# A change to a kernel

A Trainium2 kernel in Tile. Each change is traced through the code before it is run; then its result is given, and at the end why.

## The inputs

From the reference program:

~~~python
D_MODEL = 1024
BATCH = 1
SEQ = 512
DEPTH = 1
MEM_LEN = 256
MIX_WIDTH = 768
N_BRANCHES = 3
RNN_BLOCKS = 8
RNN_BLOCK = MIX_WIDTH // RNN_BLOCKS
RNN_CONV = 4
LRU_C = 8.0
GLA_HEADS = 4
GLA_DK = MIX_WIDTH // 2 // GLA_HEADS
GLA_DV = MIX_WIDTH // GLA_HEADS
GLA_LOW_RANK = 16
GLA_NORMALIZER = 16.0
GLA_CHUNK = 64
MEM_HEADS = 4
MEM_HEAD_DIM = MIX_WIDTH // MEM_HEADS
D_FF = 3 * D_MODEL
FFN_CONV = 3
EPS = 1e-6
IN_SPLITS = (MIX_WIDTH, GLA_HEADS * GLA_DK, GLA_HEADS * GLA_DK, GLA_HEADS * GLA_DV,
             GLA_HEADS * GLA_DV, GLA_LOW_RANK, MEM_HEADS * MEM_HEAD_DIM, N_BRANCHES * D_MODEL)
N_IN = sum(IN_SPLITS)
kernel_name = "hybrid_rglru_gla_memxattn_convffn"
~~~

The reference program's inputs, by name, type and shape:

~~~text
x: float32 [1, 512, 1024]
mem: float32 [1, 256, 1024]
norm_mix: float32 [1, 1024]
w_in: float32 [1, 1024, 6928]
rnn_conv_w: float32 [1, 4, 768]
rnn_conv_b: float32 [1, 768]
rg_w_a: float32 [1, 8, 96, 96]
rg_b_a: float32 [1, 8, 96]
rg_w_x: float32 [1, 8, 96, 96]
rg_b_x: float32 [1, 8, 96]
rg_lambda: float32 [1, 768]
gla_w_decay: float32 [1, 16, 384]
gla_b_decay: float32 [1, 384]
gla_norm: float32 [1, 768]
mem_norm: float32 [1, 1024]
w_mem_kv: float32 [1, 1024, 1536]
w_branch: float32 [1, 3, 768, 1024]
w_out: float32 [1, 1024, 1024]
norm_ffn: float32 [1, 1024]
w_up: float32 [1, 1024, 6144]
ffn_conv_w: float32 [1, 3, 6144]
ffn_conv_b: float32 [1, 6144]
w_down: float32 [1, 3072, 1024]
final_norm: float32 [1024]
~~~

## The kernel

This version passes the check below. Parts that the changes do not touch are left out, as marked.

~~~python
from contextlib import ExitStack
import concourse.bass as bass
import concourse.tile as tile
from concourse import mybir
from concourse._compat import with_exitstack
from concourse.masks import make_identity
F32 = mybir.dt.float32
F32R = mybir.dt.float32r
BF16 = mybir.dt.bfloat16
I32 = mybir.dt.int32
U8 = mybir.dt.uint8
AF = mybir.ActivationFunctionType
ALU = mybir.AluOpType
AX = mybir.AxisListType
PSUM = bass.MemoryType.PSUM
P = 128
D = 1024
KD = D // P
S = 512
NT = S // P
MEM = 256
NMT = MEM // P
MIX = 768
NM = MIX // P
H = 4
DK = 96
DV = 192
CH = 64
LOW = 16
FF = 3072
NF = FF // P
EPS = 1e-6
LRU_C = 8.0
NSLOT = 53
NWB = 3
AHEAD = 2
BRANCHES = (2, 0, 1)
NRAW = 4
HT = S // 2
NWARM = 9
C_GMIX = 0
C_CONVW, C_CONVB, C_BA, C_BX, C_LAM = 8, 40, 48, 56, 64
C_BDEC, C_GNORM, C_FCW, C_FCB = 72, 76, 82, 226
C_GMEM = 274
NPAR = 282
NB = 8
HALF = D // 2
@with_exitstack
def trunk(ctx: ExitStack, tc: tile.TileContext, x, xT, mem, memT, par, wdecay, wch, wv, wg, wmk,
          wmv, wrg, wbr, wout, wup, wdown, wdown2, gffn, gfin, out):
    nc = tc.nc
    pool = lambda name, bufs, **kw: ctx.enter_context(tc.tile_pool(name=name, bufs=bufs, **kw))
    const = pool("const", 1)
    wpool = pool("wpool", NWB)
    hpool = pool("hpool", 1)
    apool = pool("apool", NSLOT)
    small = pool("small", 4)
    psm = pool("psm", 5, space=PSUM)
    pss = pool("pss", 3, space=PSUM)
    uid = [0]
    def nm(s):
        uid[0] += 1
        return f"{s}_{uid[0]}"
    def fslot(shape=(P, S)):
        return apool.tile(list(shape), F32, tag="s", name=nm("f"))
    def rslot(shape=(P, S)):
        return apool.tile(list(shape), F32R, tag="s", name=nm("r"))
    def mslot(dt=F32, shape=(P, S)):
        return hpool.tile(list(shape), dt, tag="m", name=nm("m"), bufs=8)
    def bank(shape=(P, S)):
        return psm.tile(list(shape), F32, tag="mm", name=nm("mm"))
    def sbank(shape=(P, S)):
        return pss.tile(list(shape), F32, tag="sm", name=nm("sm"))
    def stat(n, p=P):
        return small.tile([p, n], F32, tag=f"st{n}", name=nm("st"), bufs=12)
    def split(hi, lo, src, eng=None):
        nc.scalar.activation(hi, src, AF.Copy)
        (eng or nc.vector).tensor_tensor(out=lo, in0=src, in1=hi.bitcast(F32), op=ALU.subtract)
    def mm3(ps, terms, first=True, last=True, more=False):
        seq = [p for a, b, c, d in terms for p in ((a, c), (a, d))] + [(b, c) for a, b, c, d in terms]
        for i, (l, r) in enumerate(seq):
            nc.tensor.matmul(ps, lhsT=l, rhs=r, start=first and i == 0,
                             stop=last and i == len(seq) - 1, skip_group_check=more)
# ... lines 84 to 95 left out
    def meansq(src, acc, width):
        junk = small.tile([P, src.shape[-1]], BF16, tag="junk", name=nm("junk"), bufs=2)
        nc.scalar.activation(junk, src, AF.Square, scale=width ** -0.5, accum_out=acc)
# ... lines 99 to 101 left out
    def unit(dram, n, fn, parts=1):
        w = {}
        i = sum(1 for k, *_ in prog if k == "unit")
        def ready():
            w["w"] = fetch(dram, n, parts)
            for h in behind.get(i, ()):
                h()
        prog.append(("unit", [(AHEAD, ready)], lambda: fn(w["w"])))
    def made_unit(pre, fn):
        prog.append(("unit", pre, fn))
    def step(fn):
        prog.append(("step", [], fn))
    def weave(units, steps, lead=0):
        done, m = 0, max(1, len(units) - lead)
        for i, u in enumerate(units):
            unit(*u)
            upto = len(steps) * max(0, i + 1 - lead) // m
            for s in steps[done:upto]:
                step(s)
            done = max(done, upto)
        for s in steps[done:]:
            step(s)
    def fetch(dram, n, parts):
        p = dram.shape[0]
        raw = wpool.tile([p, n], F32, tag="raw", name=nm("raw"), bufs=NRAW)
        loads.append(nc.sync.dma_start(raw, dram))
        if parts in (1, 3):
            hi = wpool.tile([p, n], F32R, tag="whi", name=nm("whi"))
            lo = wpool.tile([p, n], F32R, tag="wlo", name=nm("wlo"))
# ... lines 131 to 137 left out
        def w(j, m):
            q, r = divmod(j, m // 2)
            return tuple(a[:, r * n // m:(r + 1) * n // m] for a in ts[q])
# ... lines 141 to 144 left out
        for v, (_, pre, _) in enumerate(units):
# ... lines 146 to 154 left out
    HB = D // 2
    prm = const.tile([P, NPAR], F32, name="prm")
    nc.sync.dma_start(prm[:, :KD], par[:, :KD])
    ident = const.tile([P, P], F32, name="ident")
    make_identity(nc, ident)
    ones = const.tile([P, P], F32, name="ones")
    nc.gpsimd.memset(ones, 1.0)
    warm = const.tile([P, P], F32, name="warm")
    nc.vector.memset(warm, 0.0)
    nc.scalar.activation(stat(1), warm[:, 0:1], AF.Exp)
    ps = sbank((P, P))
    for _ in range(NWARM):
        nc.tensor.matmul(ps, lhsT=warm, rhs=warm, start=True, stop=True)
    def col(c, p=P):
        return prm[:p, c:c + 1]
    def add_square(acc, a):
        sq = fslot(a.shape)
        nc.scalar.activation(sq, a, AF.Square, scale=D ** -0.5)
        if acc is not None:
            nc.vector.tensor_tensor(out=sq, in0=sq, in1=acc, op=ALU.add)
        return sq
    def mean_square(acc, n):
        ps, v = sbank((P, n)), stat(n)
        for t in range(n):
            nc.tensor.matmul(ps[:, t:t + 1], lhsT=acc[:, t * P:(t + 1) * P], rhs=ones[:, 0:1], start=True, stop=True)
        nc.vector.tensor_scalar(out=v, in0=ps, scalar1=EPS, scalar2=None, op0=ALU.add)
        return v
    def row_bcast(rstd, n):
        rb = sbank((P, n * P))
        for t in range(n):
            dg = small.tile([P, P], F32, tag="dg", name=nm("dg"), bufs=2)
            nc.vector.tensor_scalar(out=dg, in0=ident, scalar1=rstd[:, t:t + 1], scalar2=None, op0=ALU.mult)
            nc.tensor.matmul(rb[:, t * P:(t + 1) * P], lhsT=ones, rhs=dg, start=True, stop=True)
        o = fslot((P, n * P))
        nc.scalar.activation(o, rb, AF.Copy)
        return o
    def channel_major(w, ks, rhs, lo=0, hi=S, ps=None):
        ps = bank() if ps is None else ps
        mm3(ps[:, lo:hi], [w(k, ks) + tuple(r[:, lo:hi] for r in rhs(k)) for k in range(ks)])
        return ps
    def token_units(dram, n, lhs, nt, evac, nk=4):
        pst = []
        def fn(i, w):
            if i == 0:
                pst.extend(bank((P, n)) for _ in range(nt))
            for t in range(nt):
                mm3(pst[t], [(*lhs(2 * i + j, t), *w(j, 2)) for j in range(2)], i == 0, i == nk - 1)
                if i == nk - 1:
                    evac(t, pst[t])
        return [(dram[i], 2 * n, lambda w, i=i: fn(i, w)) for i in range(nk)]
    def token_held(dram, n, lhs, nt, evac, between=None, nk=4):
        ws = []
        def fn(i, w):
            ws.append(w)
            if i < nk - 1:
                return
            for t in range(nt):
                ps = bank((P, n))
                for c in range(nk):
                    mm3(ps, [(*lhs(2 * c + j, t), *ws[c](j, 2)) for j in range(2)], c == 0, c == nk - 1)
                    if c == 0 and t >= 2 and between is not None:
                        between(t - 2)
                evac(t, ps)
        return [(dram[i], 2 * n, lambda w, i=i: fn(i, w), 2) for i in range(nk)]
    def seven(src, n, np, lhs, pre, read, far=AHEAD):
        raw, w, banks = {}, {}, {}
        def load(q, p):
            raw[q, p] = [fslot((P, n)) for _ in range(2)]
            for j in range(2):
                loads.append(nc.sync.dma_start(raw[q, p][j], src(q, p)[:, j, :]))
        def add(to, q, p):
            for j in range(2):
                nc.gpsimd.dma_start(raw[to, p][j], src(q, p)[:, j, :], accum_op=ALU.add)
        def direct(q, p):
            raw[q, p] = wpool.tile([P, 2, n], F32, tag="raw", name=nm("raw"), bufs=NRAW)
            loads.append(nc.sync.dma_start(raw[q, p], src(q, p)))
        def ready(key, q, p):
            hi = wpool.tile([P, 2, n], F32R, tag="whi", name=nm("whi"))
            lo = wpool.tile([P, 2, n], F32R, tag="wlo", name=nm("wlo"))
            if isinstance(raw[q, p], list):
                for j in range(2):
                    split(hi[:, j, :], lo[:, j, :], raw[q, p][j])
            else:
                split(hi, lo, raw.pop((q, p)))
            w[key, p] = hi, lo
        def run(key, p):
            ws = w.pop((key, p))
            b = key[0]
            for i in range(2):
                if key[1] == "1" and p == 0:
                    banks[b, i] = bank((P, n))
                mm3(banks[b, i], [(*lhs(key, p, j, i), ws[0][:, j, :], ws[1][:, j, :]) for j in range(2)],
                    key[1] == "1" and p == 0, p == np - 1, key[1] != "1")
                if p == np - 1:
                    read(key, i, banks[b, i])
        steps = {
            "a1": ("B11", [(6, lambda p: load("B11", p))]),
            "a2": ("B21", [(far, lambda p: direct("B21", p))]),
            "c1": ("B11", [(6, lambda p: add("B11", "B12", p))]),
            "c2": ("B22", [(far, lambda p: direct("B22", p))]),
            "b1": ("B11", [(6, lambda p: add("B11", "B22", p))]),
            "b2": ("B12", [(10, lambda p: load("B12", p)), (7, lambda p: add("B12", "B22", p))]),
            "b3": ("B11", [(6, lambda p: add("B11", "B21", p))]),
        }
        us = []
        for key, (q, before) in steps.items():
            for p in range(np):
                us.append(([(m, lambda f=f, p=p: f(p)) for m, f in before] +
                           [(AHEAD, lambda key=key, q=q, p=p: ready(key, q, p))] +
                           [(m, lambda f=f, p=p: f(p)) for m, f in pre.get(key, ())],
                           lambda key=key, p=p: run(key, p)))
        return us
    def blend(us, fast, steps=()):
        for i, u in enumerate(us):
            unit(*u)
            for l, f in ((fast, lambda v: made_unit(*v)), (steps, step)):
                for v in l[len(l) * i // len(us):len(l) * (i + 1) // len(us)]:
                    f(v)
    hh = hpool.tile([P, KD, S], F32R, name="hh", tag="hh")
    hl = hpool.tile([P, KD, S], F32R, name="hl", tag="hl")
    xs = {"T": [mslot() for _ in range(KD)], "r": []}
    def x_split(ks):
        for k in ks:
            r, g, src = (rslot(), rslot()), col(C_GMIX + k), xs["T"][k]
            nc.scalar.activation(r[0], src, AF.Copy, scale=g)
            nc.vector.scalar_tensor_tensor(out=r[1], in0=src, scalar=g, in1=r[0].bitcast(F32),
                                           op0=ALU.mult, op1=ALU.subtract)
            xs["r"].append(r)
    def x_squares(ks):
        for k in ks:
            xs["acc"] = add_square(xs.get("acc"), xs["T"][k])
    def x_rstd():
        xs["rstd"] = r = rsqrt(mean_square(xs.pop("acc"), NT))
        xs["sc"], xs["nsc"] = (const.tile([P, NT], F32, name=n) for n in ("xsc", "xnsc"))
        nc.vector.tensor_scalar(out=xs["sc"], in0=r, scalar1=DV ** -0.5, scalar2=None, op0=ALU.mult)
        nc.vector.tensor_scalar(out=xs["nsc"], in0=r, scalar1=-DV ** -0.5, scalar2=None, op0=ALU.mult)
    def x_bcast():
        xs["rb"] = row_bcast(xs["rstd"], NT)
    def x_norm(k):
        f = xs["T"][k]
        nc.vector.scalar_tensor_tensor(out=f, in0=f, scalar=col(C_GMIX + k), in1=xs["rb"], op0=ALU.mult, op1=ALU.mult)
        split(hh[:, k, :], hl[:, k, :], f)
    mq = []
    def queries(ps):
        r = (rslot(), rslot())
        split(*r, ps)
        mq.append(r)
    def start():
        raw = [wpool.tile([P, D], F32, tag="raw", name=nm("raw"), bufs=NRAW) for _ in range(2)]
        whi, wlo = ([wpool.tile([P, D], F32R, tag=t, name=nm(t)) for _ in range(2)] for t in ("whi", "wlo"))
# ... lines 305 to 317 left out
        ps = [bank(), bank()]
# ... lines 319 to 332 left out
    weave(qu[1:2], [x_rstd])
    weave(qu[2:3], [lambda: mem_load(1), x_bcast])
    weave(qu[3:], xn[:2])
    mT = []
    mst = {}
    def mem_load(i):
        raw = wpool.tile([P, 4, MEM], F32, tag="raw", name=nm("raw"), bufs=NRAW)
        nc.sync.dma_start(raw, memT[:, 4 * i:4 * i + 4, :])
        def use():
            for j in range(4):
                r, g = rslot((P, 2, MEM)), col(C_GMEM + 4 * i + j)
                nc.scalar.activation(r[:, 0, :], raw[:, j, :], AF.Copy, scale=g)
                nc.vector.scalar_tensor_tensor(out=r[:, 1, :], in0=raw[:, j, :], scalar=g,
                                               in1=r[:, 0, :].bitcast(F32), op0=ALU.mult, op1=ALU.subtract)
                mT.append(r)
            for j in (0, 2):
                mst["acc"] = add_square(mst.get("acc"), raw[:, j:j + 2, :])
        use()
    def mem_rstd():
        with tc.high_priority():
            mem_rsqrt(mst.pop("acc"))
    def mem_rsqrt(acc):
        nc.vector.tensor_tensor(out=acc[:, 0, :], in0=acc[:, 0, :], in1=acc[:, 1, :], op=ALU.add)
        mst["r"] = rsqrt(mean_square(acc[:, 0, :], NMT))
    def mem_bcast():
        mst["rb"] = row_bcast(mst["r"], NMT)
    mk = []
    pending = []
    def key_unit(i):
        def fn(w):
            ps = bank((P, MEM))
            mm3(ps, [(*w(k, KD), mT[k][:, 0, :], mT[k][:, 1, :]) for k in range(KD)])
            pending.append((i, ps))
            while i >= 3 and pending:
                keys(*pending.pop(0))
        return wmk[i], D, fn
    def keys(i, ps):
        f = fslot((P, MEM))
        nc.vector.tensor_tensor(out=f, in0=ps, in1=mst["rb"], op=ALU.mult)
        halves = (slice(0, 64), slice(64, P)) if i % 3 == 1 else (slice(0, P),)
        for hf, rows in enumerate(halves):
            r = rslot((P, 2, MEM))
            if len(halves) == 2:
                nc.vector.memset(r[halves[1 - hf]].bitcast(F32), 0.0)
            split(r[rows, 0, :], r[rows, 1, :], f[rows])
            mk.append(r)
    mvp = []
    def mem_values():
        mvp.extend([[[mslot(F32R, (P, 2, 256)) for j in range(2)] for pr in range(2)] for t in range(NMT)])
        for t in range(NMT):
            for pr in range(2):
                for j in range(2):
                    nc.gpsimd.memset(mvp[t][pr][j][:, 0, DV:].bitcast(F32), 0.0)
    def value_units(pr):
        def evac(t, ps):
            hi, lo = (m[:, :, 0:DV] for m in mvp[t][pr])
            src, g = ps.rearrange("p (a b) -> p a b", a=2), mst["r"][:, t:t + 1]
            nc.scalar.activation(hi, src, AF.Copy, scale=g)
            nc.vector.scalar_tensor_tensor(out=lo, in0=src, scalar=g, in1=hi.bitcast(F32),
                                           op0=ALU.mult, op1=ALU.subtract)
        return token_units(wmv[pr], 2 * DV, lambda k, t: tuple(mT[k][:, j, t * P:(t + 1) * P] for j in range(2)),
                           NMT, evac)
    behind[2] = [lambda: mem_load(0)]
    vu = value_units(0) + value_units(1)
    step(mem_rstd)
    ku = [key_unit(i) for i in range(NM)]
    weave(ku[:3], xn[2:4])
    step(mem_bcast)
    weave(ku[3:], xn[4:6])
    weave(vu[:2], xn[6:] + [mem_values])
    weave(vu[2:], [])
    hT = lambda k, t: (hh[:, k, t * P:(t + 1) * P], hl[:, k, t * P:(t + 1) * P])
    def proj_in(i, evac):
        return wch[i], D, lambda w: evac(channel_major(w, KD, lambda k: (hh[:, k, :], hl[:, k, :])))
    xr = [None] * NB
    def conv(src, b):
        f = fslot((DK, S))
        nc.scalar.activation(f, src, AF.Identity, scale=col(C_CONVW + 24 + b, DK), bias=col(C_CONVB + b, DK))
        for j in (2, 1, 0):
            n = 3 - j
            nc.vector.scalar_tensor_tensor(out=f[:, n:], in0=src[:, :S - n], scalar=col(C_CONVW + 8 * j + b, DK),
                                           in1=f[:, n:], op0=ALU.mult, op1=ALU.add)
        xr[b] = f
    qs, ks, zr = [], [], []
    dpool = pool("spill", 1, space=bass.MemoryType.DRAM)
    qk = [dpool.tile([DK, S], F32, tag=f"qk{i}", name=nm("qk")) for i in range(2 * H)]
    def piece(ps, i):
        b, r = divmod(i, 3)
        if r == 0:
            zr.append(fslot((DK, S)))
        nc.scalar.activation(zr[b][32 * r:32 * r + 32, :], ps[DK:P], AF.Copy)
        if r == 2:
            conv(zr[b], 4 + b)
    def rnn_evac(ps, i):
        conv(ps[:DK], i)
        piece(ps, i)
    def qk_evac(ps, i):
        f = fslot()
        nc.scalar.activation(f[:DK], ps[:DK], AF.Copy, scale=DK ** -0.5 if i < 4 else 1.0)
        nc.gpsimd.dma_start(qk[i], f[:DK])
        piece(ps, 4 + i)
    oc = []
    def attention(pr):
# ... lines 436 to 455 left out
        def flip(j):
            for mt in range(NMT):
                pt = sbank()
                for t in range(NT):
                    nc.tensor.transpose(pt[:, t * P:(t + 1) * P], probs[t][:, j, mt * P:(mt + 1) * P], ident)
                PT[j][mt] = (rslot(), rslot())
                split(*PT[j][mt], pt)
        def values(i):
            ps = sbank()
            mm3(ps, [(*(m.rearrange("p a b -> p (a b)")[:, c:c + P] for m in mvp[mt][pr]), *PT[j][mt])
                     for c, j in (((0, 0),), ((128, 0), (192, 1)), ((320, 1),))[i] for mt in range(NMT)])
            r = (rslot(), rslot())
            split(*r, ps)
            oc.append(r)
        return [lambda t=t: scores(t) for t in range(NT)] + [lambda j=j: flip(j) for j in range(2)] + \
            [lambda i=i: values(i) for i in range(3)]
    weave([proj_in(6 + i, lambda ps, i=i: rnn_evac(ps, i)) for i in range(4)] +
          [proj_in(10 + i, lambda ps, i=i: qk_evac(ps, i)) for i in range(8)],
          attention(0) + attention(1))
    merged = []
    mr = []
    def branch(n, acts, d, gt=None):
        g = [gt]
        def gate(ps):
            g[0] = fslot()
            nc.scalar.activation(g[0], ps, AF.Sigmoid)
        def proj(w):
            pp = channel_major(w, NM, lambda k: acts[k])
            if n == BRANCHES[0]:
                merged.append(mslot())
                nc.vector.tensor_tensor(out=merged[d], in0=pp, in1=g[0], op=ALU.mult)
                return
            nc.vector.tensor_tensor(out=g[0], in0=pp, in1=g[0], op=ALU.mult)
            nc.vector.tensor_tensor(out=merged[d], in0=merged[d], in1=g[0], op=ALU.add)
            if n == BRANCHES[2]:
                r = (rslot(), rslot())
                split(*r, merged[d])
                mr.append(r)
        return [proj_in(18 + 8 * n + d, gate), (wbr[n, d], MIX, proj)]
    lsc, nsc = const.tile([P, NB], F32, name="lsc"), const.tile([P, NB], F32, name="nsc")
    def lru_rate():
# ... lines 497 to 511 left out
        nc.vector.tensor_scalar(out=nsc, in0=lsc, scalar1=-1.0, scalar2=None, op0=ALU.mult)
    oa = []
    lru = {}
    def lru_split(b):
        lru["x", b] = (rslot((DK, S)), rslot((DK, S)))
        split(*lru["x", b], xr[b])
    def lru_weights(g):
        return wrg[g], 8 * DK, lambda w: lru.__setitem__(("w", g), w), 2
    def lru_gates(b):
        w = lru["w", b // 4]
        for kind in range(2):
            ps = bank((DK, S))
            mm3(ps, [(*w(4 * kind + b % 4, 8), *lru["x", b])])
            lru[kind, b] = f = fslot((DK, S))
            nc.scalar.activation(f, ps, AF.Sigmoid, bias=col((C_BA, C_BX)[kind] + b, DK))
        del lru["x", b]
    def lru_decay(g):
        bs = range(4 * g, 4 * g + 4)
        for b in bs:
            lru["aw", b] = fslot((DK, S)), fslot((DK, S))
            nc.scalar.activation(lru["aw", b][0], lru[0, b], AF.Exp, scale=lsc[:DK, b:b + 1])
        for b in bs:
            r = lru[0, b]
            lru["last"] = nc.scalar.activation(r, r, AF.Tanh, scale=nsc[:DK, b:b + 1])
    def lru_square(b):
        a, w = lru["aw", b]
        nc.vector.tensor_tensor(out=w, in0=a, in1=a, op=ALU.mult)
        nc.vector.scalar_tensor_tensor(out=w, in0=w, scalar=1.0, in1=lru.pop((0, b)), op0=ALU.add, op1=ALU.mult)
    def lru_root(g):
        with tc.issue_after(lru["last"].ins):
            for i in range(4):
                w = lru["aw", 4 * g + i][1]
                nc.scalar.activation(w, w, AF.Sqrt)
    of = []
    def lru_scan(b):
        a, w = lru.pop(("aw", b))
        gi = lru.pop((1, b))
        nc.vector.tensor_tensor(out=gi, in0=gi, in1=xr[b], op=ALU.mult)
        nc.vector.tensor_tensor(out=w, in0=w, in1=gi, op=ALU.mult)
        if b < 4:
            of.append(fslot())
            gi = of[b][:DK]
        nc.vector.tensor_tensor_scan(out=gi, data0=a, data1=w, initial=0.0, op0=ALU.mult, op1=ALU.add)
        if b < 4:
            return
        for r in range(3):
            i = 3 * (b - 4) + r
            t, o = (i, DK) if i < 4 else (i // 4 + 3, 32 * (i % 4))
            if t >= 4 and o == 0:
                of.append(fslot())
            nc.scalar.activation(of[t][o:o + 32, :], gi[32 * r:32 * r + 32, :], AF.Copy)
            if o == DK:
                rr = (rslot(), rslot())
                split(*rr, of[t])
                oa.append(rr)
    each = lambda fn, bs: [lambda b=b: fn(b) for b in bs]
    lo, hi = range(4), range(4, 8)
    b2 = [u for d in range(KD) for u in branch(2, oc, d)]
    for s in each(lru_split, lo):
        step(s)
    step(lru_rate)
    weave([lru_weights(0)] + b2[:4], each(lru_gates, lo), 1)
    step(lambda: lru_decay(0))
    weave([lru_weights(1)] + b2[4:8], each(lru_square, lo) + [lambda: lru_root(0)] + each(lru_split, hi))
    weave(b2[8:12], [s for p in zip(each(lru_scan, lo), each(lru_gates, hi)) for s in p])
    step(lambda: lru_decay(1))
    weave(b2[12:], each(lru_square, hi) + [lambda: lru_root(1)] + each(lru_scan, hi))
    HP = 2 * DV
    flat2 = lambda a: a.rearrange("p a b -> p (a b)")
    gla = {}
    vt = [[None, None] for _ in range(NT)]
    sg = [[None, None] for _ in range(NT)]
    chm = const.tile([DK, S], F32, name="chm")
    nc.gpsimd.memset(chm, 1.0)
    nc.gpsimd.memset(chm.rearrange("p (n c) -> p n c", c=P)[:, :, 0:1], 0.0)
    mki = const.tile([P, NT, P], U8, name="mki")
    def causal():
        msk = fslot((P, NT, P))
        nc.gpsimd.memset(msk, 1.0)
        nc.gpsimd.affine_select(out=msk, in_=msk, compare_op=ALU.is_ge, fill=0.0, base=0, pattern=[[0, NT], [1, P]],
                                channel_multiplier=-1)
        nc.vector.tensor_copy(mki, msk)
    hsum = {}
    def h_quarter(r, c, p):
        f = hsum["f", r, c, p] = fslot((P, 2, HT))
        a, b = (v[:, 4 * c - 4 + 2 * p:4 * c - 2 + 2 * p, (r - 1) * HT:r * HT].bitcast(F32) for v in (hh, hl))
        nc.vector.tensor_tensor(out=f, in0=a, in1=b, op=ALU.add)
        return f
    def h_ready(key, p, a):
        hsum[key, p] = rslot((P, 2, HT)), rslot((P, 2, HT))
        split(*hsum[key, p], a)
    def h_sum1(p):
        a, b = h_quarter(2, 1, p), h_quarter(2, 2, p)
        nc.vector.tensor_tensor(out=b, in0=a, in1=b, op=ALU.subtract)
        h_ready("c1", p, b)
    def h_sum4(p):
        tt = nc.vector.tensor_tensor
        a, b, s3, s1 = h_quarter(1, 1, p), h_quarter(1, 2, p), hsum["f", 2, 1, p], hsum["f", 2, 2, p]
        tt(out=s3, in0=a, in1=s3, op=ALU.subtract)
        tt(out=a, in0=s1, in1=a, op=ALU.subtract)
        tt(out=b, in0=b, in1=a, op=ALU.add)
        h_ready("c2", p, b)
    def h_sum23(p):
        h_ready("b1", p, hsum["f", 1, 1, p])
        h_ready("b2", p, hsum["f", 2, 1, p])
    def h_lhs(key, p, j, i):
        tk = slice(i * P, (i + 1) * P)
        if (key, p) in hsum:
            return tuple(a[:, j, tk] for a in hsum[key, p])
        k = 2 * p + j + (4 if key in ("a2", "b3") else 0)
        t = 2 + i if key == "b3" else i
        return hh[:, k, t * P:(t + 1) * P], hl[:, k, t * P:(t + 1) * P]
    def v_read(key, i, ps):
        tt = nc.vector.tensor_tensor
        z = ps[:, :HP]
        if key == "a1":
            if i == 0:
                gla["zd"] = fslot((P, NT, LOW))
            gla["k", i] = fslot((P, HP + LOW))
            nc.scalar.activation(gla["k", i], ps, AF.Copy)
        elif key == "a2":
            vt[i][0] = fslot((P, 2, DV))
            nc.scalar.activation(flat2(vt[i][0]), z, AF.Copy)
            nc.vector.tensor_copy(gla["zd"][:, i, :], ps[:, HP:])
        elif key in ("c1", "c2"):
            t = i + 2 if key == "c1" else i
            vt[t][1] = fslot((P, 2, DV))
            tt(out=flat2(vt[t][1]), in0=z, in1=gla["k", i][:, :HP], op=ALU.subtract)
        elif key in ("b1", "b2"):
            d = flat2(vt[i if key == "b1" else i + 2][1])
            tt(out=d, in0=d, in1=z, op=ALU.subtract)
        else:
            vt[2 + i][0] = fslot((P, 2, DV))
            k = gla.pop(("k", i))
            tt(out=flat2(vt[2 + i][0]), in0=k[:, :HP], in1=z, op=ALU.add)
            tt(out=gla["zd"][:, 2 + i, :], in0=k[:, HP:], in1=ps[:, HP:], op=ALU.add)
    def silu(t, hp, z):
        s = fslot((P, 2, DV))
        nc.scalar.activation(flat2(s), z, AF.Sigmoid)
        nc.vector.tensor_tensor(out=flat2(s), in0=flat2(s), in1=z, op=ALU.mult)
        sg[t][hp] = s
    def g_read(key, i, z):
        tt = nc.vector.tensor_tensor
        if key == "a1":
            gla["g", i] = fslot((P, HP))
            nc.scalar.activation(gla["g", i], z, AF.Copy)
        elif key == "a2":
            silu(i, 0, z)
        elif key in ("c1", "c2"):
            d = gla["g", key, i] = fslot((P, HP))
            tt(out=d, in0=z, in1=gla["g", i], op=ALU.subtract)
        elif key in ("b1", "b2"):
            d = gla.pop(("g", "c2" if key == "b1" else "c1", i))
            tt(out=d, in0=d, in1=z, op=ALU.subtract)
            silu(i if key == "b1" else i + 2, 1, d)
        else:
            d = gla.pop(("g", i))
            tt(out=d, in0=d, in1=z, op=ALU.add)
            silu(i + 2, 0, d)
    def v_fast():
        return seven(lambda q, p: wv[p, int(q[1]) - 1, int(q[2]) - 1], HP + LOW, 2, h_lhs,
                     {"c1": [(4, h_sum1)], "c2": [(5, h_sum4)], "b1": [(4, h_sum23)]}, v_read, 4)
    def g_fast():
        return seven(lambda q, p: wg[p, int(q[1]) - 1, int(q[2]) - 1], HP, 2, h_lhs, {}, g_read, 4)
    def decay_in():
        wy = fslot((LOW, H, DK))
        nc.sync.dma_start(wy, wdecay)
        pz = sbank((LOW, S))
        for t in range(NT):
            nc.tensor.transpose(pz[:, t * P:(t + 1) * P], gla["zd"][:, t, :], ident)
        zd, wyr = (rslot((LOW, S)), rslot((LOW, S))), (rslot((LOW, H, DK)), rslot((LOW, H, DK)))
        split(*zd, pz)
        split(*wyr, wy)
        gla["z"] = zd, wyr
    ea, gc = [], []
    def qk_back():
        for i in range(2 * H):
            f = fslot()
            nc.gpsimd.dma_start(f[:DK], qk[i])
            (qs if i < 4 else ks).append(f)
    def decay_logit(h):
        zd, wyr = gla["z"]
        ps = sbank((DK, S))
        mm3(ps, [(wyr[0][:, h, :], wyr[1][:, h, :], zd[0], zd[1])])
        b = col(C_BDEC + h, DK)
        f, m = fslot((DK, S)), fslot((DK, S))
        nc.scalar.activation(f, ps, AF.Abs, bias=b)
        nc.vector.tensor_scalar(out=m, in0=ps, scalar1=b, scalar2=0.0, op0=ALU.add, op1=ALU.min)
        ea.append(f)
        gc.append(m)
    def decay_log():
        for h in range(H):
            last = nc.scalar.activation(ea[h], ea[h], AF.Exp, scale=-1.0)
        with tc.issue_after(last.ins):
            for h in range(H):
                gla["last"] = nc.scalar.activation(ea[h], ea[h], AF.Ln, bias=1.0)
    IG = 1.0 / 16.0
    dec = const.tile([DK, H, NT], F32, name="dec")
    qi = []
    def decay_apply(h):
        by_chunk = lambda a: a.rearrange("p (n c) -> p n c", c=P)
        at = lambda a, i: by_chunk(a)[:, :, i:i + 1].broadcast_to([DK, NT, P])
        nc.vector.tensor_tensor(out=gc[h], in0=gc[h], in1=ea[h], op=ALU.subtract)
        g = ea[h]
        nc.vector.tensor_tensor_scan(out=g, data0=chm, data1=gc[h], initial=0.0, op0=ALU.mult, op1=ALU.add)
        nc.vector.tensor_tensor(out=by_chunk(gc[h]), in0=at(g, P - 1), in1=by_chunk(g), op=ALU.subtract)
        m, e, q2 = fslot((DK, S)), fslot((DK, S)), fslot((DK, S))
        nc.vector.tensor_tensor(out=by_chunk(m), in0=by_chunk(g), in1=at(g, CH - 1), op=ALU.subtract)
        with tc.issue_after(gla["last"].ins):
            nc.scalar.activation(gc[h], gc[h], AF.Exp, scale=IG)
            nc.scalar.activation(q2, g, AF.Exp, scale=IG)
            nc.scalar.activation(e, m, AF.Exp, scale=IG)
            nc.scalar.activation(m, m, AF.Exp, scale=-IG)
        nc.vector.tensor_tensor(out=gc[h], in0=gc[h], in1=ks[h][:DK], op=ALU.mult)
        nc.vector.tensor_copy(dec[:, h, :], by_chunk(q2)[:, :, P - 1])
        nc.vector.tensor_tensor(out=q2, in0=q2, in1=qs[h][:DK], op=ALU.mult)
        qi.append(q2)
        nc.vector.tensor_tensor(out=qs[h][:DK], in0=qs[h][:DK], in1=e, op=ALU.mult)
        nc.vector.tensor_tensor(out=ks[h][:DK], in0=ks[h][:DK], in1=m, op=ALU.mult)
    kt = []
    def k_end(t):
        ps = sbank((P, H, DK))
        for h in range(H):
            nc.tensor.transpose(ps[:, h, :], gc[h][:, t * P:(t + 1) * P], ident[:DK, :DK])
        kt.append(fslot((P, H, DK)))
        nc.scalar.activation(kt[t], ps, AF.Copy)
    sT = []
    def intra(h):
        ps = sbank((P, NT, P))
        for t in range(NT):
            tk = slice(t * P, (t + 1) * P)
            nc.tensor.matmul(ps[:, t, :], lhsT=ks[h][:DK, tk], rhs=qs[h][:DK, tk], start=True, stop=True)
        f = fslot((P, NT, P))
        nc.gpsimd.memset(f, 0.0)
        nc.vector.copy_predicated(f, mki, ps)
        sT.append(f)
    states = [[None] * NT for _ in range(2)]
    def state(n, hp):
        st = states[hp][n + 1] = fslot((DK, 2, DV))
        ps = sbank((DK, 2, DV))
        for j in range(2):
            nc.tensor.matmul(ps[:, j, :], lhsT=kt[n][:, 2 * hp + j, :], rhs=vt[n][hp][:, j, :],
                             start=True, stop=True)
        if n == 0:
            nc.vector.tensor_copy(st, ps)
            return
        for j in range(2):
            nc.vector.scalar_tensor_tensor(out=st[:, j, :], in0=states[hp][n][:, j, :],
                                           scalar=dec[:, 2 * hp + j, n:n + 1], in1=ps[:, j, :],
                                           op0=ALU.mult, op1=ALU.add)
    def gla_out(t, hp):
        ps = sbank((P, 2, DV))
        for j in range(2):
            h = 2 * hp + j
            nc.tensor.matmul(ps[:, j, :], lhsT=sT[h][:, t, :], rhs=vt[t][hp][:, j, :], start=True, stop=t == 0)
            if t:
                nc.tensor.matmul(ps[:, j, :], lhsT=qi[h][:, t * P:(t + 1) * P], rhs=states[hp][t][:, j, :],
                                 start=False, stop=True)
        o = fslot((P, 2, DV))
        nc.vector.tensor_copy(o, ps)
        if t == 0:
            gla["ss", hp] = stat(2 * NT)
        for j in range(2):
            meansq(o[:, j, :], gla["ss", hp][:, 2 * t + j:2 * t + j + 1], DV)
        gla["o", t, hp] = o
    def gla_norm(hp):
        tot = stat(2 * NT)
        nc.vector.tensor_scalar(out=tot, in0=gla["ss", hp], scalar1=EPS, scalar2=None, op0=ALU.add)
        y = rsqrt(tot)
        for t in range(NT):
            o = gla.pop(("o", t, hp))
            for j in range(2):
                g = sg[t][hp][:, j, :]
                nc.vector.scalar_tensor_tensor(out=g, in0=o[:, j, :], scalar=y[:, 2 * t + j:2 * t + j + 1], in1=g,
                                               op0=ALU.mult, op1=ALU.mult)
    ob = []
    def gla_flip(m):
        pt = sbank()
        for t in range(NT):
            nc.tensor.transpose(pt[:, t * P:(t + 1) * P], flat2(sg[t][m // 3])[:, (m % 3) * P:(m % 3 + 1) * P], ident)
        hi, lo = rslot(), rslot()
        gn = col(C_GNORM + m)
        nc.scalar.activation(hi, pt, AF.Copy, scale=gn)
        nc.vector.scalar_tensor_tensor(out=lo, in0=pt, scalar=gn, in1=hi.bitcast(F32), op0=ALU.mult, op1=ALU.subtract)
        ob.append((hi, lo))
    step(causal)
    b0 = [u for d in range(KD) for u in branch(0, oa, d)]
    gates = {}
    def hold(d):
        def evac(ps):
            gates[d] = fslot()
            nc.scalar.activation(gates[d], ps, AF.Sigmoid)
        return proj_in(18 + 8 + d, evac)
    held = [hold(d) for d in range(KD)]
    b0 = b0[0:3:2] + [b0[i] for i in range(16) if i not in (0, 2)]
    blend(b0[:7], v_fast() + g_fast())
    weave(b0[7:] + held[:2], [decay_in, qk_back] + [lambda h=h: decay_logit(h) for h in range(H)] + [decay_log] +
          [lambda h=h: decay_apply(h) for h in range(H)])
    tiles = range(NT)
    for u, steps in zip(held[2:], (
            each(k_end, tiles) + each(intra, range(H)),
            [lambda n=n, hp=hp: state(n, hp) for n in range(2) for hp in range(2)],
            [lambda hp=hp: state(2, hp) for hp in range(2)] + [lambda t=t: gla_out(t, 0) for t in tiles],
            [lambda: gla_norm(0)] + [lambda t=t: gla_out(t, 1) for t in tiles],
            each(gla_flip, range(3)) + [lambda: gla_norm(1)],
            each(gla_flip, range(3, 6)))):
        weave([u], steps)
    for d in range(KD):
        def late(w, d=d):
            branch(1, ob, d, gates.pop(d))[1][2](w)
        weave([(wbr[1, d], MIX, late)], [])
    x2 = [[None, None] for _ in range(NT)]
    def residual(j):
        for t in range(NT):
            x2[t][j] = mslot()
            nc.sync.dma_start(x2[t][j], x[t * P:(t + 1) * P, j * HB:(j + 1) * HB])
    gb = {}
    def gain_rows(src):
        for j in range(2):
            gb[j] = fslot()
            with tc.issue_after(loads[-1].ins):
                nc.sync.dma_start(gb[j], src[:, j * HB:(j + 1) * HB])
    msq = {}
    def down_units(wd, acts, after, between=None, left=None, nk=4):
        def evac(t, ps, c):
            nc.vector.tensor_tensor(out=x2[t][c], in0=x2[t][c], in1=ps, op=ALU.add)
            if c == 0:
                msq[t] = stat(2)
            meansq(x2[t][c], msq[t][:, c:c + 1], D)
            if c == 1:
                after(t)
            elif left is not None:
                left(t)
        lhs = lambda k, t: tuple(a[:, t * P:(t + 1) * P] for a in acts[k])
        add = lambda c: lambda t, ps: evac(t, ps, c)
        return token_units(wd[0], HB, lhs, NT, add(0), nk) + token_held(wd[1], HB, lhs, NT, add(1), between, nk)
    def rstd(t):
        tot, ss = stat(1), msq.pop(t)
        nc.vector.scalar_tensor_tensor(out=tot, in0=ss[:, 0:1], scalar=EPS, in1=ss[:, 1:2], op0=ALU.add, op1=ALU.add)
        return rsqrt(tot)
    def normed(t, j, y):
        xn = fslot()
        nc.vector.scalar_tensor_tensor(out=xn, in0=x2[t][j], scalar=y, in1=gb[j],
                                       op0=ALU.mult, op1=ALU.mult)
        return xn
    h2 = {}
    def norm2(t):
        y = rstd(t)
        h2["xn", t] = [normed(t, j, y) for j in range(2)]
    def norm2_flip(t):
        if t == 0:
            h2["h"] = hpool.tile([P, KD, S], F32R, name="h2h", tag="hh")
            h2["l"] = hpool.tile([P, KD, S], F32R, name="h2l", tag="hl")
        xn = h2.pop(("xn", t))
        for g in range(2):
            pt = sbank((P, 4, P))
            for k in range(4):
                nc.tensor.transpose(pt[:, k, :], xn[g][:, k * P:(k + 1) * P], ident)
            split(*(h2[a][:, 4 * g:4 * g + 4, t * P:(t + 1) * P] for a in "hl"), pt)
    step(lambda: gain_rows(gffn))
    wo = down_units(wout, mr, norm2, norm2_flip)
    step(lambda: residual(0))
    weave(wo[:4], [])
    step(lambda: residual(1))
    weave(wo[4:], [])
    h2k = lambda k: (h2["h"][:, k, :], h2["l"][:, k, :])
    def up_evac(ps, f):
        a = fslot()
        nc.scalar.activation(a, ps, AF.Identity, scale=col(C_FCW + 96 + f), bias=col(C_FCB + f))
        for j in (1, 2):
            nc.vector.scalar_tensor_tensor(out=a[:, j:], in0=ps[:, :S - j], scalar=col(C_FCW + 48 * (2 - j) + f),
                                           in1=a[:, j:], op0=ALU.mult, op1=ALU.add)
        return a
    uph = {}
    def up_done(ps, i, half, keep):
        uph[half] = up_evac(ps, NF * half + i)
        if half:
            a, b = uph[0], uph[1]
            nc.scalar.activation(a, a, AF.Gelu_apprx_tanh)
            nc.vector.tensor_tensor(out=a, in0=a, in1=b, op=ALU.mult)
            keep(a)
    def up_units(tiles, keep, early=0):
        us = []
        first = []
        for n in range(2 * len(tiles)):
            i, half = tiles[n // 2], n % 2
            if n < early:
                def fn(w, n=n):
                    first.append((w, channel_major(w, KD, h2k, 0, S // 2)))
                    if n != 1:
                        norm2_flip(2 + n // 2)
                    if n == early - 1:
                        for m, (v, ps) in enumerate(first):
                            channel_major(v, KD, h2k, S // 2, S, ps)
                            up_done(ps, tiles[m // 2], m % 2, keep)
                us.append((wup[NF * half + i], D, fn, 2))
            else:
                us.append((wup[NF * half + i], D,
                           lambda w, i=i, half=half: up_done(channel_major(w, KD, h2k), i, half, keep)))
        return us
    kept = {}
    def down_fast(at, np, acts, first, last):
        a_in, a_sp = {}, {}
        def sums(p):
            A = {}
            for j in range(2):
                ev, od = acts[2 * (2 * p + j)], acts[2 * (2 * p + j) + 1]
                for r in range(2):
                    A[1 + r, 1, j], A[1 + r, 2, j] = ev[:, r * HT:(r + 1) * HT], od[:, r * HT:(r + 1) * HT]
            s1, s2 = fslot((P, 2, HT)), fslot((P, 2, HT))
            tt = nc.vector.tensor_tensor
            for j in range(2):
# ... lines 924 to 926 left out
            both = lambda r, c: [A[r, c, j] for j in range(2)]
            a_in.update({("a1", p): both(1, 1), ("a2", p): both(1, 2), ("c1", p): s1, ("b1", p): s2,
                         ("b2", p): both(2, 1), ("b3", p): both(2, 2)})
        def sum4(p):
            a_in["c2", p] = a_in["a1", p]
            for j in range(2):
                nc.vector.tensor_tensor(out=a_in["a1", p][j], in0=a_in["a2", p][j], in1=a_in["b1", p][:, j, :],
                                        op=ALU.add)
        def act_ready(key, p):
            hi, lo = rslot((P, 2, HT)), rslot((P, 2, HT))
            a = a_in[key, p]
            if isinstance(a, list):
                for j in range(2):
                    split(hi[:, j, :], lo[:, j, :], a[j])
            else:
                split(hi, lo, a)
            a_sp[key, p] = hi, lo
        def put(t, c, src, op=ALU.add):
            nc.vector.tensor_tensor(out=x2[t][c], in0=x2[t][c], in1=src, op=op)
        def read(key, i, ps):
            if key == "a1":
                if first:
                    kept[i] = fslot()
                    nc.scalar.activation(kept[i], ps, AF.Copy)
                else:
                    nc.vector.tensor_tensor(out=kept[i], in0=kept[i], in1=ps, op=ALU.add)
                if not last:
                    return
                f = kept[i]
                put(2 + i, 0, f)
                put(i, 1, f, ALU.subtract)
                put(2 + i, 1, f, ALU.subtract)
            else:
                put(*{"a2": (i, 0, ps), "c1": (2 + i, 1, ps), "c2": (i, 1, ps), "b1": (i, 1, ps, ALU.subtract),
                      "b2": (2 + i, 1, ps, ALU.subtract), "b3": (2 + i, 0, ps)}[key])
        pre = {k: [(2, lambda p, k=k: act_ready(k, p))] for k in ("a2", "c1", "b1", "b2", "b3")}
        pre["a1"] = [(3, sums), (1, lambda p: act_ready("a1", p))]
        pre["c2"] = [(3, sum4), (2, lambda p: act_ready("c2", p))]
        return seven(lambda q, p: wdown[at + p, int(q[1]) - 1, int(q[2]) - 1], HB, np,
                     lambda key, p, j, i: tuple(a[:, j, i * P:(i + 1) * P] for a in a_sp[key, p]), pre, read)
    def final_left(t):
        b = stat(1)
        nc.vector.tensor_scalar(out=b, in0=msq[t][:, 0:1], scalar1=EPS, scalar2=None, op0=ALU.add)
        xg = fslot()
        nc.gpsimd.tensor_tensor(out=xg, in0=x2[t][0], in1=gb[0], op=ALU.mult)
        lefts[t] = b, xg
    lefts = {}
    def final(t):
        b, xl = lefts.pop(t)
        ss = msq.pop(t)
        root, h, y, u = stat(1), stat(1), stat(1), stat(1)
        nc.scalar.activation(root, ss[:, 1:2], AF.Sqrt, bias=b)
# ... lines 979 to 986 left out
        nc.sync.dma_start(out[t * P:(t + 1) * P, HB:], xr)
        nc.scalar.activation(xl, xl, AF.Copy, scale=y)
        nc.scalar.dma_start(out[t * P:(t + 1) * P, :HB], xl)
    acts = [[] for _ in range(3)]
    def halves(a):
        r = (rslot(), rslot())
        split(*r, a)
        acts[2].append(r)
    weave(up_units(range(12), acts[0].append, 3), [])
    blend(up_units(range(12, 20), acts[1].append), down_fast(0, 3, acts[0], True, False))
    blend(up_units(range(20, NF), halves), down_fast(3, 2, acts[1], False, True))
    step(lambda: gain_rows(gfin))
    weave(down_units(wdown2, acts[2], final, None, final_left, 2), [])
    emit()
def _layouts(np, v):
    f = {k: np.asarray(a, dtype=np.float32) for k, a in v.items()}
    x, mem = f["x"][0], f["mem"][0]
    def rows(a):
        return a.reshape(a.shape[0] // P, P, a.shape[1]).transpose(1, 0, 2)
    def chan(a):
        n = a.shape[1] // P
        return rows(a).reshape(P, -1, n, P).transpose(2, 0, 1, 3).reshape(n, P, -1)
    def tok(a, c):
        n = a.shape[1] // c
        return rows(a).reshape(P, 4, 2, n, c).transpose(3, 1, 0, 2, 4).reshape(n, 4, P, 2 * c)
    def quarters(a):
        c = a.shape[1] // 2
        return a.reshape(2, 2, 2, P, 2, c).transpose(1, 0, 4, 3, 2, 5)
    def cols(a):
        return a.reshape(-1, P).T
# ... lines 1017 to 1020 left out
    mixed = [*(rnn[:, i * DK:(i + 1) * DK] for i in range(4)), *(a[:, i * DK:(i + 1) * DK] for a in (q, k) for i in range(4))]
    ext = [c for a, p in zip(mixed, pieces) for c in (a, rnn[:, p])]
    wch = chan(np.concatenate([mq, *ext, gate], axis=1))
    def blocks(a):
        return a.reshape(NB, DK).T
    wa, wx = f["rg_w_a"][0], f["rg_w_x"][0]
    wrg = np.stack([np.concatenate([*wa[4 * g:4 * g + 4], *wx[4 * g:4 * g + 4]], axis=1) for g in range(2)])
    wbr = [f["w_branch"][0, n] for n in range(3)]
    rows0 = np.concatenate([*(np.r_[i * DK:(i + 1) * DK, pieces[i]] for i in range(4)), np.r_[512:768]])
    wbr[0] = wbr[0][rows0]
    par = np.zeros((P, NPAR), np.float32)
    for j in range(4):
# ... lines 1033 to 1035 left out
    par[:DK, C_BDEC:C_BDEC + 4] = f["gla_b_decay"][0].reshape(H, DK).T
    par[:, C_GNORM:C_GNORM + 6] = cols(f["gla_norm"][0])
    for j in range(3):
        par[:, C_FCW + 48 * j:C_FCW + 48 * j + 48] = cols(f["ffn_conv_w"][0, j])
# ... lines 1040 to 1044 left out
    return {
        "x": x, "xT": rows(x.T), "mem": mem, "memT": rows(mem.T), "par": par,
        "wdecay": f["gla_w_decay"][0].reshape(LOW, H, DK),
        "wch": wch, "wv": quarters(np.concatenate([vv[:, :384], dec, vv[:, 384:], np.zeros_like(dec)], axis=1)), "wg": quarters(gg),
        "wmk": chan(kv[:, :MIX]), "wmv": tok(kv[:, MIX:], 384),
        "wrg": wrg, "wbr": np.stack([chan(a) for a in wbr]),
        "wout": tok(f["w_out"][0], 512), "wup": chan(f["w_up"][0]),
        "wdown": wd[:20 * P].reshape(5, 2, 2, P, 2, HALF).transpose(0, 2, 4, 3, 1, 5),
# ... lines 1053 to 1055 left out
def kernel(**inputs):
# ... lines 1057 to 1061 left out
    for name, a in _layouts(np, inputs).items():
        a = np.ascontiguousarray(a)
        arrays[f"in_{name}"] = a
        args.append(nc.dram_tensor(f"in_{name}", a.shape, F32, kind="ExternalInput").ap())
    args.append(nc.dram_tensor("out", (S, D), F32, kind="ExternalOutput").ap())
# ... lines 1067 to 1071 left out
~~~

## The check

Each version is built for the chip and then run in the instruction-level simulator with its race detector on. The run must end, and the outputs must be finite and agree with the reference within bounds. A version can fail by a data race, a semaphore race, a deadlock, NaN or inf, wrong values, a read of memory that it has not written, or a refusal by the build. The simulator fills memory that was never written with NaN and refuses most reads of bytes that still belong to an earlier tile. Tile gives a tile its slot at its first write; tiles of one tag take their slots in the order in which the code first writes them, while other ready work may be reordered; a deadlock over slots is found when the kernel is built.

## Change 1, to the kernel above

~~~diff
--- before.py
+++ after.py
@@ -559,11 +559,10 @@
             t, o = (i, DK) if i < 4 else (i // 4 + 3, 32 * (i % 4))
             if t >= 4 and o == 0:
                 of.append(fslot())
-            nc.scalar.activation(of[t][o:o + 32, :], gi[32 * r:32 * r + 32, :], AF.Copy)
-            if o == DK:
-                rr = (rslot(), rslot())
-                split(*rr, of[t])
-                oa.append(rr)
+            nc.gpsimd.dma_start(of[t][o:o + 32, :], gi[32 * r:32 * r + 32, :])
+    def lru_out(t):
+        oa.append((rslot(), rslot()))
+        split(*oa[t], of[t])
     each = lambda fn, bs: [lambda b=b: fn(b) for b in bs]
     lo, hi = range(4), range(4, 8)
     b2 = [u for d in range(KD) for u in branch(2, oc, d)]
@@ -597,23 +596,20 @@
         a, b = (v[:, 4 * c - 4 + 2 * p:4 * c - 2 + 2 * p, (r - 1) * HT:r * HT].bitcast(F32) for v in (hh, hl))
         nc.vector.tensor_tensor(out=f, in0=a, in1=b, op=ALU.add)
         return f
-    def h_ready(key, p, a):
-        hsum[key, p] = rslot((P, 2, HT)), rslot((P, 2, HT))
+    def h_ready(key, p):
+        a, hsum[key, p] = hsum[key, p], (rslot((P, 2, HT)), rslot((P, 2, HT)))
         split(*hsum[key, p], a)
     def h_sum1(p):
         a, b = h_quarter(2, 1, p), h_quarter(2, 2, p)
+        hsum["c1", p] = b
         nc.vector.tensor_tensor(out=b, in0=a, in1=b, op=ALU.subtract)
-        h_ready("c1", p, b)
     def h_sum4(p):
         tt = nc.vector.tensor_tensor
         a, b, s3, s1 = h_quarter(1, 1, p), h_quarter(1, 2, p), hsum["f", 2, 1, p], hsum["f", 2, 2, p]
         tt(out=s3, in0=a, in1=s3, op=ALU.subtract)
         tt(out=a, in0=s1, in1=a, op=ALU.subtract)
         tt(out=b, in0=b, in1=a, op=ALU.add)
-        h_ready("c2", p, b)
-    def h_sum23(p):
-        h_ready("b1", p, hsum["f", 1, 1, p])
-        h_ready("b2", p, hsum["f", 2, 1, p])
+        hsum["c2", p], hsum["b1", p], hsum["b2", p] = b, a, s3
     def h_lhs(key, p, j, i):
         tk = slice(i * P, (i + 1) * P)
         if (key, p) in hsum:
@@ -645,32 +641,32 @@
             k = gla.pop(("k", i))
             tt(out=flat2(vt[2 + i][0]), in0=k[:, :HP], in1=z, op=ALU.add)
             tt(out=gla["zd"][:, 2 + i, :], in0=k[:, HP:], in1=ps[:, HP:], op=ALU.add)
-    def silu(t, hp, z):
+    def silu(t, hp):
+        z = gla.pop(("z", t, hp))
         s = fslot((P, 2, DV))
         nc.scalar.activation(flat2(s), z, AF.Sigmoid)
         nc.vector.tensor_tensor(out=flat2(s), in0=flat2(s), in1=z, op=ALU.mult)
         sg[t][hp] = s
     def g_read(key, i, z):
         tt = nc.vector.tensor_tensor
-        if key == "a1":
-            gla["g", i] = fslot((P, HP))
-            nc.scalar.activation(gla["g", i], z, AF.Copy)
-        elif key == "a2":
-            silu(i, 0, z)
+        if key in ("a1", "a2"):
+            d = gla[("g", i) if key == "a1" else ("z", i, 0)] = fslot((P, HP))
+            nc.scalar.activation(d, z, AF.Copy)
         elif key in ("c1", "c2"):
-            d = gla["g", key, i] = fslot((P, HP))
+            d = gla["z", i + 2 if key == "c1" else i, 1] = fslot((P, HP))
             tt(out=d, in0=z, in1=gla["g", i], op=ALU.subtract)
         elif key in ("b1", "b2"):
-            d = gla.pop(("g", "c2" if key == "b1" else "c1", i))
+            d = gla["z", i if key == "b1" else i + 2, 1]
             tt(out=d, in0=d, in1=z, op=ALU.subtract)
-            silu(i if key == "b1" else i + 2, 1, d)
         else:
-            d = gla.pop(("g", i))
+            d = gla["z", i + 2, 0] = gla.pop(("g", i))
             tt(out=d, in0=d, in1=z, op=ALU.add)
-            silu(i + 2, 0, d)
     def v_fast():
+        pre = {k: [(2, lambda p, k=k: h_ready(k, p))] for k in ("c1", "c2", "b1", "b2")}
+        pre["c1"].append((7, h_sum1))
+        pre["c2"].append((7, h_sum4))
         return seven(lambda q, p: wv[p, int(q[1]) - 1, int(q[2]) - 1], HP + LOW, 2, h_lhs,
-                     {"c1": [(4, h_sum1)], "c2": [(5, h_sum4)], "b1": [(4, h_sum23)]}, v_read, 4)
+                     pre, v_read, 4)
     def g_fast():
         return seven(lambda q, p: wg[p, int(q[1]) - 1, int(q[2]) - 1], HP, 2, h_lhs, {}, g_read, 4)
     def decay_in():
@@ -795,31 +791,32 @@
         nc.vector.scalar_tensor_tensor(out=lo, in0=pt, scalar=gn, in1=hi.bitcast(F32), op0=ALU.mult, op1=ALU.subtract)
         ob.append((hi, lo))
     step(causal)
-    b0 = [u for d in range(KD) for u in branch(0, oa, d)]
     gates = {}
-    def hold(d):
+    def hold(n, d):
         def evac(ps):
-            gates[d] = fslot()
-            nc.scalar.activation(gates[d], ps, AF.Sigmoid)
-        return proj_in(18 + 8 + d, evac)
-    held = [hold(d) for d in range(KD)]
-    b0 = b0[0:3:2] + [b0[i] for i in range(16) if i not in (0, 2)]
-    blend(b0[:7], v_fast() + g_fast())
-    weave(b0[7:] + held[:2], [decay_in, qk_back] + [lambda h=h: decay_logit(h) for h in range(H)] + [decay_log] +
-          [lambda h=h: decay_apply(h) for h in range(H)])
-    tiles = range(NT)
-    for u, steps in zip(held[2:], (
-            each(k_end, tiles) + each(intra, range(H)),
+            gates[n, d] = fslot()
+            nc.scalar.activation(gates[n, d], ps, AF.Sigmoid)
+        return proj_in(18 + 8 * n + d, evac)
+    def held(n, acts, d):
+        return wbr[n, d], MIX, lambda w: branch(n, acts, d, gates.pop((n, d)))[1][2](w)
+    g0, p0 = [hold(0, d) for d in range(KD)], [held(0, oa, d) for d in range(KD)]
+    tiles, heads = range(NT), range(H)
+    blend(g0[:6], v_fast(), each(lru_out, range(NM)))
+    weave(g0[6:], [decay_in, qk_back] + each(decay_logit, heads))
+    blend(p0[:6], g_fast(), [decay_log] + each(decay_apply, heads))
+    for u, steps in zip(p0[6:] + [hold(1, d) for d in range(KD)], (
+            each(k_end, tiles),
+            each(intra, range(2)),
+            each(intra, range(2, 4)) + [lambda t=t: silu(t, 0) for t in tiles],
             [lambda n=n, hp=hp: state(n, hp) for n in range(2) for hp in range(2)],
-            [lambda hp=hp: state(2, hp) for hp in range(2)] + [lambda t=t: gla_out(t, 0) for t in tiles],
+            [lambda t=t: silu(t, 1) for t in tiles] + [lambda hp=hp: state(2, hp) for hp in range(2)],
+            [lambda t=t: gla_out(t, 0) for t in tiles],
             [lambda: gla_norm(0)] + [lambda t=t: gla_out(t, 1) for t in tiles],
-            each(gla_flip, range(3)) + [lambda: gla_norm(1)],
-            each(gla_flip, range(3, 6)))):
+            [lambda: gla_norm(1)] + each(gla_flip, range(2)),
+            each(gla_flip, range(2, 4)),
+            each(gla_flip, range(4, 6)))):
         weave([u], steps)
-    for d in range(KD):
-        def late(w, d=d):
-            branch(1, ob, d, gates.pop(d))[1][2](w)
-        weave([(wbr[1, d], MIX, late)], [])
+    weave([held(1, ob, d) for d in range(KD)], [])
     x2 = [[None, None] for _ in range(NT)]
     def residual(j):
         for t in range(NT):
~~~

### Trace

1. The diff, hunk by hunk.
- `lru_scan`: the ScalarE copy into `of[t]` becomes a `nc.gpsimd.dma_start`, SBUF to SBUF. The split into `oa` moves to a new `lru_out(t)`. Tag "s".
- `h_ready`, `h_sum1`, `h_sum4`: the sums are stored unsplit in `hsum` and split later. `h_sum23` is gone. Tag "s".
- `silu`, `g_read`: raw z goes to `gla["z", t, hp]`, and the sigmoid comes later.
- `v_fast`: `pre` gets distances 7 and 2.
- Schedule: `hold(n, d)` and `held` replace `b0` and `late`. All eight branch-0 gates are taken before any projection, `v_fast` is blended with the gates, decay input, `qk_back` and logits follow, and `g_fast` is blended with the projections.

2. The DMA in `lru_scan`. b=4 gives i=0..2, so t=0..2 and o=96. b=5 gives t=3, o=96, then t=4 at o=0 and 32. b=6 gives t=4 at 64 and 96, then t=5 at 0. b=7 gives t=5 at 32, 64, 96. All six `of` tiles have 128 rows, with rows 0..95 of the first four from the scan. Both sides are F32, so there is no cast, and each 32-row slice starts on a whole row of its tensor. `lru_out` runs for t=0..5 in order, so `oa[t]` is the tuple just appended. Closed by `each(lru_out, range(NM))`, since `p0` reads `oa` only afterwards.

3. Are the sums intact when split late? `h_sum1` leaves A21−A22 in `f,2,2`. `h_sum4` only reads it as `s1` and overwrites `s3`, `a` and `b`, so a late `h_ready("c1", p)` reads the same value. b1 takes `a` and b2 takes `s3`, the tiles `h_sum23` named. `a, hsum[key, p] = hsum[key, p], (...)` evaluates its right side first. No fault.

4. Are the z names written before `silu` pops them? a2 writes ("z",0..1,0), b3 writes ("z",2..3,0), c1 writes ("z",2..3,1), and c2 writes ("z",0..1,1), with b1 and b2 correcting in place. `silu` comes after `g_fast`. Names close.

5. Does tag "s" with `NSLOT = 53` hold the new lifetimes? `emit` is partly left out; the pairs (m, fn) are taken as "m units ahead", and the long holds below do not depend on that detail.
`blend(g0[:6], v_fast(), ...)` with 14 fast units gives boundaries 2,4,7,9,11,14. Positions: gate 0; a1 at 1,2; gate 3; a2 at 4,5; gate 6; c1 at 7,8; c2 at 9,11 around gate 10; b1 at 12,14 around gate 13; b2 at 15,17 around gate 16; b3 at 18,19. Gates 6 and 7 are at 20 and 21, and `g_fast` begins at 23.

6. First trips. At position 0 the live "s" tiles are 6 `of` and 4 B11 raws (loaded 6 ahead): 10. `oc` has ended with the last branch-2 unit. One gate and two h quarters make 13. By position 2, four more quarters and two `gla["k"]` have arrived, and `lru_out(0)` nets one: 20.
Middle: by position 9 the count is about 39, with B12's four raws, c1 and c2 splits, four `vt`, and `zd`. Around position 13 it is about 45. Everything so far fits.

7. End of `v_fast`, after position 19:
- `oa`: 12, read by every branch-0 projection, the last one after `g_fast`.
- gates (0,0..5): 6, each read by its own `p0`.
- `hsum` splits for c1, c2, b1, b2: 4 keys × 2 p × 2 = 16. `g_fast` passes the same `h_lhs`, whose `(key, p) in hsum` reads them again.
- `vt`: 8, read by `state` and `gla_out`.
- `zd`: 1.
- `g_fast` B11 raws, loaded 6 ahead at 17 and 18: 4.
Total 47.

8. `weave(g0[6:], [decay_in, qk_back] + each(decay_logit, heads))`: six steps over two units, three after each. Gate 6 makes 48. `decay_in` adds `wy` (ended by its split), four splits of `zd` and `wyr`, and ends `zd`: 51. `qk_back` then asks for eight `fslot()` tiles, each first written by `nc.gpsimd.dma_start(f[:DK], qk[i])` and read no earlier than `decay_apply`. 51 + 8 = 59 against 53. Two logits per head add eight more, and gate 7 one: 68 in all, of which at most 66 are live at once, since the four splits of `zd` and `wyr` end before the last head's pair is written. Even without the early B11 raws the demand is 62.

9. Could later work be pulled forward to release slots? A projection `p0[d]` needs no new "s" tile, since `g[0]` is multiplied in place, so its gate can end early. But the tag "mm" has five banks, written in code order: p0_0, two for a1, p0_1, two for a2, p0_2, two for c1. The a1 and a2 banks are evacuated by `nc.scalar.activation(d, z, AF.Copy)` into new "s" tiles, whose first writes stand behind `qk_back` and all the logits. Four banks stay occupied; the fifth serves p0_0 to p0_2 and then one c1 bank. The second c1 bank never comes, so p0_3 and beyond do not start. At most three gates are released.
`oa` needs p0_7 to end, and the `hsum` splits need their `g_fast` matmuls to finish. c1's first half alone does not release any, since i=0 and i=1 both read those tiles.
So 59 − 3 = 56 still exceeds 53 within `qk_back`, and the logits need more before a1 can be evacuated.

10. Is one of the held items overcounted? `h_lhs` tests the key before falling back to `hh`, and no line removes the splits from `hsum`, so 16 stands. `oa` is six pairs, 12. In the earlier order `qk_back` followed the whole of `g_fast`, when the 16 splits had ended, and no gate was held for eight units of its own branch; that agrees with 53 sufficing there. The step 6 figures may be off by one or two, which does not close a gap of 15.

11. Remaining places. `held(1, ob, d)` calls `branch(...)[1][2]`, the projection, with the popped gate; names match `gates[n, d]`. `copy_predicated`, `state`, and `gla_out` are unchanged in operands. `gla_norm(0)` follows `silu(t, 0)` and `gla_norm(1)` follows `silu(t, 1)`. No value fault shows.

12. Weighing. The data paths close by name and order. The certain fault is the slot demand in tag "s" at `qk_back`: the DMA's destination waits for slots whose last readers are `g_fast` and `p0` work, and that work waits on banks whose evacuation needs later slots of the same tag. The forecast is a deadlock over slots, found at build time.

Verdict before the run: it deadlocks (chance of passing: 5 in 100).

### Result

The version deadlocked.

~~~text
DeadlockException: Deadlock detected!
Tile m_943_4651 (needed by I-4652, InstDMACopy from kernel.py::824) is waiting for a slot of tag 'm' of pool 'hpool' (bufs=8); all of that tag's slots are held by m_365_1867, m_385_1955, m_410_2055, m_424_2129, m_443_2213, m_465_2309, m_490_2409, m_499_2483.
Tile sm_659_3227 (needed by I-3228, InstMatmult from kernel.py::82) is waiting for a slot of tag 'sm' of pool 'pss' (bufs=3); all of that tag's slots are held by sm_646_3170, sm_653_3211, sm_656_3219.
Tile whi_700_3444 (needed by I-3446, InstActivation from kernel.py::77) is waiting for a slot of tag 'whi' of pool 'wpool' (bufs=3); all of that tag's slots are held by whi_672_3288, whi_676_3310, whi_692_3418.
Tile f_648_3175 (needed by I-3177, InstTensorScalarPtr from kernel.py::695) is waiting for a slot of tag 's' of pool 'apool' (bufs=53); all of that tag's slots are held by f_543_2690, f_544_2699, f_565_2789, f_566_2797, f_578_2860, f_582_2874, f_583_2882, f_597_2951, f_610_3030, f_613_3038, f_614_3039, f_618_3062, f_619_3063, f_623_3090, f_624_3099, f_631_3137, f_638_3154, f_639_3156, f_640_3158, f_641_3160, f_642_3162, f_643_3164, f_644_3166, f_645_3168, f_647_3174, r_525_2608, r_526_2609, r_545_2702, r_546_2703, r_555_2749, r_556_2750, r_569_2803, r_570_2804, r_571_2819, r_572_2820, r_575_28 [cut]
Tile raw_740_3719 (needed by I-3720, InstDMACopy from kernel.py::127) is waiting for a slot of tag 'raw' of pool 'wpool' (bufs=4); all of that tag's slots are held by raw_694_3422, raw_699_3442, raw_712_3529, raw_727_3618.
If the tiles on a line above must be live at the same time, raise bufs= for their tag or give some of them another tag.
  line 1064, in kernel: with tile.TileContext(nc) as tc:
~~~

## Trying a fix

Step 8 found the demand: `f_648` (line 695, `m` in `decay_logit`) waits for tag `s` behind `qk_back`'s `f_638` to `f_645` and `f_647`; the list is cut. A repair must run `g_fast`, which ends the `hsum` splits, before `qk_back`, with fewer gates held.

~~~diff
--- before.py
+++ after.py
@@ -803,6 +803,7 @@
     tiles, heads = range(NT), range(H)
     blend(g0[:6], v_fast(), each(lru_out, range(NM)))
-    weave(g0[6:], [decay_in, qk_back] + each(decay_logit, heads))
-    blend(p0[:6], g_fast(), [decay_log] + each(decay_apply, heads))
+    weave(p0[:2], [])
+    blend(p0[2:6], g_fast())
+    weave(g0[6:], [decay_in, qk_back] + each(decay_logit, heads) + [decay_log] + each(decay_apply, heads))
     for u, steps in zip(p0[6:] + [hold(1, d) for d in range(KD)], (
             each(k_end, tiles),
~~~

`g_fast` starts with 12 `oa`, 8 `vt`, `zd`, 16 splits and 4 raws, plus three gates; B12 and its results bring about 51 of 53. The decay then starts without splits or raws and reaches about 50 at the logits, 49 in `decay_apply`. All ten units of the later loop remain. The risk is the thin margin and the left-out part of `emit`, or a later fault that the deadlock hid, such as a race on the new DMA. Chance of passing: 77 in 100.

The patched version passed the check.

The run confirms the order and the slot total; the 51, 50 and 49 stay hand counts, and the patched version was not run on a chip. The patch cures the fault. "A repair must" says too much: the run shows that this order is enough, not that no other repair would do. It gives up `decay_log` and `decay_apply` inside `g_fast`, and the decay input and logits before it. Whether `weave(p0[:2], [])` is needed was not tested alone. "`qk_back`'s `f_638` to `f_645` and `f_647`": the last is the first logit's `f`.

## Why change 1 failed

A tile of tag "s" gets its slot at its first write, in code order. A result that goes into a new tile of that tag cannot be stored while an earlier-coded first write of the tag waits, even where storing it would let slots be freed. The rule comes from the check's text and the message.

The cycle: `g_fast` a1 and c1 are evacuated into new "s" tiles, which are coded after the logits. `banks[b, i]` uses `b = key[0]`, so a2 and c2 add into the banks that a1 and c1 left unread, and cannot run. Their weights likely keep the "whi" slots, so later `p0` units get none, and gates, `oa` and the remaining splits never end.

Before the change, `v_fast() + g_fast()` ran to its end before `decay_in` and `qk_back`, with few gates held meanwhile. That order protected the 53 slots.

On a chip. The build stops while the instructions are being ordered, so no program exists and nothing reaches a chip.

The trace in hindsight. The forecast was right. Steps 7 and 8 decided it: the live tiles after `v_fast`, and `qk_back` and the logits before `g_fast` can release.

Step 9, "Four banks stay occupied; the fifth serves p0_0 to p0_2 and then one c1 bank": false. a1 and a2 share two banks, c1 takes two more, and no "mm" waiter is printed. "The second c1 bank never comes": c1 likely ran, releasing four splits.

Step 9, "56 still exceeds 53 within `qk_back`": all eight tiles got slots (f_638 to f_645); the stop is the tenth write from `qk_back` on.

Step 10, "16 stands": likely 12 were held at the stop. "A gap of 15" leaves out the three gates of step 9, the four c1 splits, and that at most 66 are live at once: 66 less 7 is 59, a gap of 6. "No gate was held for eight units" is false of the earlier order's branch-1 gates: `held` took all eight before the first `late`, though none of these before `qk_back`.

Step 12, "the DMA's destination waits": the "s" waiter is I-3177, a logit's output.

"At most three gates" agrees with the list. Step 5 leaned on the left-out `emit`.

To carry over. When a schedule is reordered under one shared slot tag, count what is live at each new first write, and check whether the work that frees slots must itself first write that tag later. Follow bank reuse through its key (`key[0]` here) before naming the link that closes the cycle.
